# A change to a kernel

A Trainium2 kernel in raw Bass. Each change is traced through the code before it is run; then its result is given, and at the end why.

## The inputs

From the reference program:

~~~python
D_MODEL = 1024
BATCH = 1
SEQ = 1024
DEPTH = 2
N_MIXERS = 2
HEAD_DIM = 64
N_ATTN_HEADS = D_MODEL // (2 * HEAD_DIM)
ATTN_QK_DIM = 2 * N_ATTN_HEADS * HEAD_DIM
ATTN_V_DIM = N_ATTN_HEADS * 2 * HEAD_DIM
NA_HEADS = D_MODEL // HEAD_DIM
GRID_W = 64
NA_KH = 8
NA_KW = 16
D_FF = 2816
CONV_W = 3
Q_BLOCK = 128
LN_EPS = 1e-5
RMS_EPS = 1e-5
kernel_name = "hybrid_diffattn_natten_convffn_deepnorm"
_drawn_inputs = setup_inputs
def setup_inputs(seed: int = 0) -> dict:
    key = jax.random.key(seed)
    ks = jax.random.split(key, 20)
    n_a = (DEPTH + 1) // 2
    n_b = DEPTH // 2
    beta = (8.0 * DEPTH) ** -0.25
    sd = D_MODEL ** -0.5
    nrm = jax.random.normal
    x = nrm(ks[0], (BATCH, SEQ, D_MODEL), jnp.float32)
    attn_w_qk = nrm(ks[1], (n_a, D_MODEL, 2 * ATTN_QK_DIM), jnp.float32) * sd
    attn_w_v = nrm(ks[2], (n_a, D_MODEL, ATTN_V_DIM), jnp.float32) * (sd * beta)
    attn_w_qkv = jnp.concatenate([attn_w_qk, attn_w_v], axis=-1)
    attn_w_o = nrm(ks[3], (n_a, ATTN_V_DIM, D_MODEL), jnp.float32) * (ATTN_V_DIM ** -0.5 * beta)
    attn_lambda = nrm(ks[4], (n_a, 4, HEAD_DIM), jnp.float32) * 0.1
    attn_subln_g = 1.0 + 0.02 * nrm(ks[5], (n_a, 2 * HEAD_DIM), jnp.float32)
    na_dim = NA_HEADS * HEAD_DIM
    na_w_qk = nrm(ks[6], (n_b, D_MODEL, 2 * na_dim), jnp.float32) * sd
    na_w_v = nrm(ks[7], (n_b, D_MODEL, na_dim), jnp.float32) * (sd * beta)
    na_w_qkv = jnp.concatenate([na_w_qk, na_w_v], axis=-1)
    na_b_qkv = 0.01 * nrm(ks[8], (n_b, 3 * na_dim), jnp.float32)
    na_rpb = 0.05 * nrm(ks[9], (n_b, NA_HEADS, 2 * NA_KH - 1, 2 * NA_KW - 1), jnp.float32)
    na_w_o = nrm(ks[10], (n_b, na_dim, D_MODEL), jnp.float32) * (na_dim ** -0.5 * beta)
    na_b_o = 0.01 * nrm(ks[11], (n_b, D_MODEL), jnp.float32)
    ffn_w_in = nrm(ks[12], (DEPTH, D_MODEL, 2 * D_FF), jnp.float32) * (sd * beta)
    ffn_b_in = 0.01 * nrm(ks[13], (DEPTH, 2 * D_FF), jnp.float32)
    ffn_conv_w = nrm(ks[14], (DEPTH, CONV_W, 2 * D_FF), jnp.float32) * (CONV_W ** -0.5)
    ffn_conv_b = 0.01 * nrm(ks[15], (DEPTH, 2 * D_FF), jnp.float32)
    ffn_w_out = nrm(ks[16], (DEPTH, D_FF, D_MODEL), jnp.float32) * (D_FF ** -0.5 * beta)
    ffn_b_out = 0.01 * nrm(ks[17], (DEPTH, D_MODEL), jnp.float32)
    ln_g = 1.0 + 0.02 * nrm(ks[18], (DEPTH, 2, D_MODEL), jnp.float32)
    ln_b = 0.02 * nrm(ks[19], (DEPTH, 2, D_MODEL), jnp.float32)
    return {"x": x, "attn_w_qkv": attn_w_qkv, "attn_w_o": attn_w_o,
            "attn_lambda": attn_lambda, "attn_subln_g": attn_subln_g,
            "na_w_qkv": na_w_qkv, "na_b_qkv": na_b_qkv, "na_rpb": na_rpb,
            "na_w_o": na_w_o, "na_b_o": na_b_o,
            "ffn_w_in": ffn_w_in, "ffn_b_in": ffn_b_in, "ffn_conv_w": ffn_conv_w,
            "ffn_conv_b": ffn_conv_b, "ffn_w_out": ffn_w_out, "ffn_b_out": ffn_b_out,
            "ln_g": ln_g, "ln_b": ln_b}
def setup_inputs(seed=0):
    import zlib
    import numpy as np
    out = dict(_drawn_inputs(seed))
    spreads = {}
    factors = {'attn_lambda': 24.162,
     'attn_subln_g': 8.0,
     'na_b_qkv': 8.0,
     'na_rpb': 49.261,
     'na_b_o': 8.0,
     'ffn_b_in': 25.325,
     'ffn_conv_b': 26.348,
     'ffn_b_out': 5.55}
    for name, (base, spread) in spreads.items():
        noise = np.random.default_rng([zlib.crc32(name.encode()), seed]).standard_normal(out[name].shape)
        drawn = base * np.exp(spread * noise) if base else spread * noise
        out[name] = __import__('jax').numpy.asarray(drawn.astype(out[name].dtype))
    for name, factor in factors.items():
        out[name] = (out[name] * factor).astype(out[name].dtype)
    return out
~~~

## The kernel

This version passes the check below. Parts that the changes do not touch are left out, as marked.

~~~python
import math
from contextlib import ExitStack
import concourse.bass as bass
from concourse import mybir
F32 = mybir.dt.float32
F32R = mybir.dt.float32r
ALU = mybir.AluOpType
ACT = mybir.ActivationFunctionType
P = 128
BANK = 512
LEFT = 48
READY_HEADS = 2
# ... lines 13 to 17 left out
class Mem:
# ... lines 19 to 24 left out
    def sb(self, name, shape, dt=F32):
        return self.ctx.enter_context(self.nc.sbuf_tensor(f"{self.prefix}_{name}", shape, dt))
# ... lines 27 to 31 left out
    def ps(self, name, shape):
        return self.ctx.enter_context(self.nc.psum_tensor(f"{self.prefix}_{name}", shape, F32))
    def sem(self, name):
        self.sems.append(self.nc.alloc_semaphore(f"{self.prefix}_{name}"))
        return self.sems[-1]
def column_tile(w, start):
    return w.rearrange("(k p) n -> p k n", p=P)[:, :, bass.ds(start, P)]
class Prefetch:
    def __init__(self, m, wraw, tiles):
        self.wraw, self.tiles, self.done = wraw, tiles, m.sem("prefetched")
# ... lines 42 to 47 left out
    def wait(self, eng):
        eng.wait_ge(self.done, 16 * len(self.tiles))
class FirstHeads:
    def __init__(self, nc, m, raw, OT, XTh, XTl, tiles, weights, prefetch):
        self.weights, self.prefetch = weights, prefetch
        self.weight_rounded, self.weight_split = m.sem("weight_rounded"), m.sem("weight_split")
        self.nc, self.raw, self.OT, self.XTh, self.XTl, self.tiles = nc, raw, OT, XTh, XTl, tiles
# ... lines 55 to 72 left out
def diff_attention_stage(nc, x, w_qkv, lam_vec, subln_g, rpb, Z, OT, XTh, XTl, ident, S, lambda_init, shared_raw, next_tiles, tail):
    D = w_qkv.shape[0]
    KT = D // P
    DH = 64
    H = D // P
# ... lines 78 to 91 left out
    with ExitStack() as ctx:
        m = Mem(nc, ctx, "da")
        wraw = shared_raw[:].rearrange("p s (k n) -> p s k n", k=KT)
        prefetch = Prefetch(m, shared_raw, next_tiles)
        wh = m.sb("wh", [P, 3, KT, P], F32R)
        wl = m.sb("wl", [P, 3, KT, P], F32R)
# ... lines 98 to 142 left out
        w_in = [m.sem(f"w_in{i}") for i in range(2)]
        w_high, w_low = m.sem("w_high"), m.sem("w_low")
# ... lines 145 to 151 left out
        inverted, scaled, combined = m.sem("inverted"), m.sem("scaled"), m.sem("combined")
        turned, t_high, t_low = m.sem("turned"), m.sem("t_high"), m.sem("t_low")
# ... lines 154 to 236 left out
        def _(pool):
# ... lines 238 to 266 left out
            def double_k(h, before):
                hold(pool, *before, pool_passed)
                for c in range(2):
                    a, b = slice(c * DH, (c + 1) * DH), slice((1 - c) * DH, (2 - c) * DH)
                    hold(pool, stack_high, 4 * h + 2 * c + 1, pool_passed)
                    nc.gpsimd.tensor_scalar(KH[b, c], KH[a, c].bitcast(F32), 1.0, 1.0, ALU.mult, ALU.mult).then_inc(kh_dup, 1)
                    hold(pool, kh_dup, 2 * h + c + 1, pool_passed)
# ... lines 274 to 503 left out
        def _(act):
# ... lines 505 to 510 left out
            def take(h, j):
                act.wait_ge(proj_done, ORDER.index(j) + 1 if isinstance(h, int) and h == 0 else 6 * h + j + 1)
                nc.scalar.activation(raw[:, j // 2, (j % 2) * BANK:(j % 2 + 1) * BANK], bank(h, j)[:], ACT.Copy,
                                     scale=-(DH ** -0.5) if j < 2 else 1.0).then_inc(proj_out, 1)
# ... lines 515 to 627 left out
        def _(dve):
# ... lines 629 to 755 left out
            nc.vector.scalar_tensor_tensor(out=neglam[:], in0=lams[:, 3:4], scalar=-lambda_init, in1=lams[:, 2:3],
                                           op0=ALU.add, op1=ALU.subtract).then_inc(lam_ready, 1)
# ... lines 758 to 761 left out
class Norm:
    EPS = 1e-5
    def __init__(self, nc, m, X, g, b, XTh, XTl, ident, turned_psum, finished, gb=None):
# ... lines 765 to 770 stand in the diff
        self.stats = m.sb("stats", [P, self.D // BANK, 6])
        self.mv = m.sb("mv", [P, TT, 2])
        self.ve = m.sb("ve", [P, TT])
        self.rstd = m.sb("rstd", [P, TT])
# ... lines 775 to 781 left out
        self.gained = m.sem("gained")
        self.scaled = m.sem("scaled")
        self.shifted, self.finished_y = m.sem("shifted"), m.sem("finished_y")
        self.turned = m.sem("turned")
        self.high_done = m.sem("high_done")
        self.low_done = m.sem("low_done")
    def wait_y(self, eng, t):
# ... lines 789 to 795 stand in the diff
    def statistics(self, dve, t):
        nc = self.nc
        for i in range(self.D // BANK):
            nc.vector.bn_stats(self.stats[:, i], self.X[:, t, i * BANK:(i + 1) * BANK]).then_inc(self.stats_done, 1)
# ... lines 800 to 803 left out
    def gain(self, dve, t):
# ... lines 805 to 807 left out
        self.nc.vector.scalar_tensor_tensor(out=x, in0=x, scalar=self.mv[:, t, 0:1], in1=self.gb[:, 0], op0=ALU.subtract,
                                            op1=ALU.mult).then_inc(self.gained, 1)
    def finish(self, dve, t):
        dve.wait_ge(self.gained, t + 1)
        dve.wait_ge(self.rooted, t + 1)
        x = self.X[:, t]
        self.nc.vector.scalar_tensor_tensor(out=x, in0=x, scalar=self.rstd[:, t:t + 1], in1=self.gb[:, 1], op0=ALU.mult,
                                            op1=ALU.add).then_inc(self.finished_y, 1)
# ... lines 816 to 822 left out
    def scale(self, act, t):
        act.wait_ge(self.gained, t + 1)
# ... lines 825 to 831 stand in the diff
        if t in self.turned_over:
            pe.wait_ge(self.low_done, self.turned_over[t] + 1)
        for k in range(self.D // P):
            last = self.nc.tensor.transpose(self.tp[t][:, k], self.X[:, t, k * P:(k + 1) * P], self.ident[:])
        last.then_inc(self.turned, 1)
    def high(self, act, t):
        act.wait_ge(self.turned, t + 1)
        self.nc.scalar.activation(self.XTh[:, :, t * P:(t + 1) * P], self.tp[t][:], ACT.Copy).then_inc(self.high_done, 1)
    def low(self, dve, t):
        dve.wait_ge(self.high_done, t + 1)
        at = (slice(None), slice(None), slice(t * P, (t + 1) * P))
        self.nc.vector.tensor_tensor(out=self.XTl[at], in0=self.tp[t][:], in1=self.XTh[at].bitcast(F32),
                                     op=ALU.subtract).then_inc(self.low_done, 1)
class SpreadNorm(Norm):
    def __init__(self, nc, m, X, g, b, XTh, XTl, ident, turned_psum, finished, gb, gained_at, scratch):
        super().__init__(nc, m, X, g, b, XTh, XTl, ident, turned_psum, finished, gb)
        self.gained_at, self.scratch = gained_at, scratch
        TT = X.shape[1]
# ... lines 850 to 862 left out
    def gain(self, dve, t):
        if t == 0:
            dve.wait_ge(self.gb_in, 32)
        if t >= 4:
            dve.wait_ge(self.scaled, t - 3)
        dve.wait_ge(self.centred, t + 1)
        self.nc.vector.scalar_tensor_tensor(out=self.gained_at[t % 4], in0=self.X[:, t], scalar=self.negmean[:, t:t + 1],
                                            in1=self.gb[:, 0], op0=ALU.add, op1=ALU.mult).then_inc(self.gained, 1)
# ... lines 871 to 874 left out
    def finish(self, dve, t):
        dve.wait_ge(self.gained, t + 1)
        dve.wait_ge(self.rooted, t + 1)
        self.nc.vector.scalar_tensor_tensor(out=self.X[:, t], in0=self.gained_at[t % 4], scalar=self.rstd[:, t:t + 1],
                                            in1=self.gb[:, 1], op0=ALU.mult, op1=ALU.add).then_inc(self.finished_y, 1)
# ... lines 880 to 882 left out
        at = slice(half * BANK, (half + 1) * BANK)
        self.nc.vector.scalar_tensor_tensor(out=self.X[:, t, at], in0=self.gained_at[t % 4][:, at], scalar=self.rstd[:, t:t + 1],
                                            in1=self.gb[:, 1, at], op0=ALU.mult, op1=ALU.add).then_inc(self.finished_y, 1)
    def scale(self, act, t):
        act.wait_ge(self.gained, t + 1)
        act.wait_ge(self.rooted, t + 1)
        self.nc.scalar.activation(self.X[:, t], self.gained_at[t % 4], ACT.Copy, scale=self.rstd[:, t:t + 1]).then_inc(self.scaled, 1)
def output_stage(nc, name, OT, w_o, b_o, x, g, b, X, XTh, XTl, ident, alpha, raw, wh, wl, next_tiles, tail):
    S, D = x.shape
    KT, TT = D // P, S // P
    with ExitStack() as ctx:
        m = Mem(nc, ctx, name)
        prefetch = Prefetch(m, raw, next_tiles)
# ... lines 896 to 902 left out
        FINISHED = (TT - 2, TT - 1)
        norm = Norm(nc, m, X, g, b, XTh, XTl, ident, tp, FINISHED)
        w_in = [m.sem(f"w_in{i}") for i in range(2)]
# ... lines 906 to 910 left out
        w_high, w_low, o_high, o_low = m.sem("w_high"), m.sem("w_low"), m.sem("o_high"), m.sem("o_low")
# ... lines 912 to 914 left out
        TURNS = {4: [0], 5: [1, 2], 6: [3, 4], 7: [5, 6, 7]}
# ... lines 916 to 1000 left out
        def _(act):
            if b_o is not None:
                act.dma_start(bias[:], b_o.rearrange("(o d) -> o d", o=1).to_broadcast([P, D])).then_inc(bias_in, 16)
            for k in range(1, KT):
# ... lines 1005 to 1016 left out
                nc.scalar.activation(XTh[:, k], oraw[:, k % 2], ACT.Copy).then_inc(o_high, 1)
# ... lines 1018 to 1026 left out
        def _(dve):
            dve.wait_ge(tail_high, 1)
            nc.vector.tensor_tensor(out=XTl[:, KT - 1], in0=tail[:], in1=XTh[:, KT - 1].bitcast(F32),
                                    op=ALU.subtract).then_inc(tail_low, 1)
            for k in range(READY_HEADS, KT - 1):
# ... lines 1032 to 1034 left out
                nc.vector.tensor_tensor(out=XTl[:, k], in0=oraw[:, k % 2], in1=XTh[:, k].bitcast(F32),
                                        op=ALU.subtract).then_inc(o_low, 1)
# ... lines 1037 to 1041 left out
            def normed(t):
                dve.wait_ge(summed, t + 1)
                if b_o is not None:
                    if t >= FIRST:
                        if t == FIRST:
                            dve.wait_ge(bias_in, 16)
                        nc.vector.tensor_tensor(out=X[:, t], in0=X[:, t], in1=bias[:], op=ALU.add).then_inc(with_bias, 1)
# ... lines 1049 to 1057 left out
            add(4), normed(3), norm.low(dve, 0)
            add(5), normed(4), norm.low(dve, 1), norm.low(dve, 2), normed(5)
            add(6), normed(6), norm.low(dve, 3), norm.low(dve, 4)
            add(7), normed(7)
# ... lines 1062 to 1068 stand in the diff
    HK = KT // 2
    S = TT * P
    NT = 2 * FT
# ... lines 1072 to 1074 left out
    OUTS = TT * (D // BANK)
    LAST = GROUPS * OUTS
    SLOTS = 4
# ... lines 1078 to 1080 left out
    with ExitStack() as ctx:
        m = Mem(nc, ctx, name)
        prefetch = None if last_layer else Prefetch(m, wraw, next_tiles)
# ... lines 1084 to 1087 left out
        H = m.sb("H", [P, 2, S + 2])
# ... lines 1089 to 1096 left out
        gain_rows = WHf[:, 4:6]
        ph = [m.ps(f"ph{i}", [P, KT, P]) for i in range(2)]
        po = m.ps("po", [P, 4, BANK])
# ... lines 1100 to 1111 stand in the diff
        piece_in = [m.sem(f"piece_in{i}") for i in range(4)]
        quad_sum, quad_high, quad_low = m.sem("quad_sum"), m.sem("quad_high"), m.sem("quad_low")
        down_in = [m.sem(f"down_in{i}") for i in range(2)]
# ... lines 1115 to 1120 left out
        made, kept, u_first, u_done = (m.sem(s) for s in ("made", "kept", "u_first", "u_done"))
        cross_h, main_part, main_h, tapped = (m.sem(s) for s in ("cross_h", "main_part", "main_h", "tapped"))
        conv_link, conv_done, gated, prod_ready, a_high, a_low = (
            m.sem(s) for s in ("conv_link", "conv_done", "gated", "prod_ready", "a_high", "a_low"))
# ... lines 1125 to 1130 stand in the diff
        def a_slot(f):
            return (WH[:, 6 + f % 2], WL[:, 6 + f % 2]) if f < FT - 2 else (WH[:, f - FT + 4], WL[:, f - FT + 4])
        def d_slot(f):
            if f < FT - 2:
                return WDh[:, f % 2], WDl[:, f % 2], WDf[:, f % 2]
            return WH[:, f - FT + 2], WL[:, f - FT + 2], wraw[:, f - FT + 2]
# ... lines 1137 to 1140 left out
        def index(f, j):
            return 7 * (f - PLAIN) + j
# ... lines 1143 to 1159 left out
        def _(sp):
# ... lines 1161 to 1163 left out
            def piece(f, gate, k):
                n = f - PLAIN
                if n:
                    sp.wait_ge(quad_sum, 5 * (n - 1) + (5 if k == 1 else 4))
                    if gate == 0 and k == 1:
                        sp.wait_ge(quad_low, index(f - 1, M3) + 1)
                    if gate == 1 and k == 2:
                        sp.wait_ge(quad_low, index(f - 1, M4) + 1)
# ... lines 1172 to 1178 left out
            def down(f):
                if f == 0:
                    sp.wait_ge(par_turned, 1)
                elif f == 1:
                    sp.wait_ge(biased, TT)
                elif f < FT - 2:
                    sp.wait_ge(down_done, OUTS * (f // 2))
                else:
                    sp.wait_ge(quad_sum, 5 * NS)
                    sp.wait_ge(quad_low, index(FT - 1, M4) + 1)
# ... lines 1189 to 1201 left out
            sp.wait_ge(made, index(FT - 1, M3) + 1)
            norm.load(sp)
            if prefetch:
                sp.wait_ge(down_low, FT)
                prefetch.start(sp)
                prefetch.wait(sp)
            for t in range(TT - 1 if last_layer else TT):
                norm.wait_y(sp, t)
                sp.dma_start(x_out[t * P:(t + 1) * P, :], X[:, t]).then_inc(y_stored[t % 2], 16)
            if last_layer:
                for half in range(2):
                    at = slice(half * BANK, (half + 1) * BANK)
                    sp.wait_ge(norm.finished_y, len(FINISHED) + half)
                    sp.dma_start(x_out[(TT - 1) * P:TT * P, at], X[:, TT - 1, at]).then_inc(y_stored[half], 16)
                sp.wait_ge(y_stored[0], 16 * (TT // 2 + 1))
            else:
                sp.wait_ge(y_stored[0], 16 * (TT // 2))
            sp.wait_ge(y_stored[1], 16 * (TT // 2))
        @block.gpsimd
        def _(pool):
            nc.gpsimd.memset(H[:, :, 0:1], 0.0).then_inc(pads_set, 1)
            nc.gpsimd.memset(H[:, :, S + 1:S + 2], 0.0).then_inc(pads_set, 1)
            def add_bias(t):
                pool.wait_ge(rescaled, t + 1)
                if t == 0:
                    pool.wait_ge(bias_in, 16)
                nc.gpsimd.tensor_tensor(out=X[:, t], in0=X[:, t], in1=bias, op=ALU.add).then_inc(biased, 1)
            def quad_add(f, j):
                n, i = f - PLAIN, index(f, j)
# ... lines 1231 to 1237 left out
            def quad_lower(f, j):
# ... lines 1239 to 1241 left out
                nc.gpsimd.tensor_tensor(out=Rl[:, i % SLOTS], in0=src, in1=Rh[:, i % SLOTS].bitcast(F32),
                                        op=ALU.subtract).then_inc(quad_low, 1)
            def down_lower(f):
                pool.wait_ge(down_high, f + 1)
                high, low, full = d_slot(f)
                nc.gpsimd.tensor_tensor(out=low, in0=full, in1=high.bitcast(F32),
                                        op=ALU.subtract).then_inc(down_low, 1)
# ... lines 1249 to 1271 left out
                down_lower(f)
            norm.set_power(pool)
# ... lines 1274 to 1282 stand in the diff
                if a and half == 0:
                    pe.wait_ge(par_set, 1)
                at = slice(half * BANK, (half + 1) * BANK)
                for k in range(KT):
                    for n, (w, x) in enumerate(((WH, XTh), (WH, XTl), (WL, XTh))):
# ... lines 1288 to 1313 left out
            def multiply(f, j, out):
# ... lines 1315 to 1317 left out
                for k in range(HK):
                    wh, wl = (part[:, i % SLOTS, k * P:(k + 1) * P] for part in (Rh, Rl))
# ... lines 1320 to 1358 left out
            def products(out, r, f0, n, first, last_f):
                t, half = r // 2, r % 2
# ... lines 1361 to 1425 left out
        def _(act):
            nc.scalar.preload_act_table(ACT.Gelu)
            def take(a):
# ... lines 1429 to 1436 left out
                nc.scalar.activation(C[:, parity], flat[parity], ACT.Identity, bias=centre[:, 1, idx:idx + 1],
                                     scale=par[:, 2, idx:idx + 1]).then_inc(up_out, 1)
# ... lines 1439 to 1480 left out
            def centre_tap(f, parity):
# ... lines 1482 to 1485 left out
                nc.scalar.activation(C[:, parity], H[:, parity, 1:S + 1], ACT.Identity, bias=par[:, 4, idx:idx + 1],
                                     scale=par[:, 2, idx:idx + 1]).then_inc(tapped, 1)
# ... lines 1488 to 1504 left out
            for t in range(4, TT):
                nc.scalar.activation(X[:, t], X[:, t], ACT.Copy, scale=alpha).then_inc(rescaled, 1)
# ... lines 1507 to 1546 left out
            for t in range(TT):
                norm.square(act, t)
                if 1 <= t <= 4:
                    norm.scale(act, t - 1)
# ... lines 1551 to 1556 stand in the diff
                for half in range(2):
                    dve.wait_ge(mix_high, 2 * c + half + 1)
                    at = slice(2 * half, 2 * half + 2)
                    high, low = places[c]
                    nc.vector.tensor_tensor(out=low[:, at], in0=po[:, at], in1=high[:, at].bitcast(F32),
                                            op=ALU.subtract).then_inc(mix_low, 1)
            def add(r):
                t, half = r // 2 % TT, r % 2
# ... lines 1565 to 1583 left out
            def low(f):
                dve.wait_ge(a_high, f + 1)
                high, out = a_slot(f)
                nc.vector.tensor_tensor(out=out, in0=C[:, 0], in1=high.bitcast(F32), op=ALU.subtract).then_inc(a_low, 1)
            def sum_u(f):
                n = f - PLAIN
                dve.wait_ge(made, index(f, M1) + 1)
# ... lines 1591 to 1598 left out
                nc.vector.tensor_tensor(out=U, in0=P11, in1=part[:, 0], op=ALU.subtract).then_inc(u_first, 1)
                dve.wait_ge(kept, 2 * n + 2)
                dve.wait_ge(u_first, n + 1)
                nc.vector.tensor_tensor(out=U, in0=U, in1=part[:, 1], op=ALU.subtract).then_inc(u_done, 1)
# ... lines 1603 to 1647 left out
            for f in range(PLAIN, FT):
# ... lines 1649 to 1673 left out
                if f % 2 == 0 and f < FT - 2:
                    done = OUTS * (f // 2 - 1)
                    left(f, 0)
                    if f == 2:
                        dve.wait_ge(biased, TT)
# ... lines 1679 to 1692 left out
            def add_last(r):
                t, half = r // 2, r % 2
                at = X[:, t, half * BANK:(half + 1) * BANK]
                dve.wait_ge(down_done, LAST + r + 1)
                nc.vector.tensor_tensor_reduce(out=at, in0=last_bank(r), in1=at, scale=1.0, scalar=0.0, op0=ALU.add, op1=ALU.add,
                                               accum_out=norm.sums[:, t, half:half + 1]).then_inc(added, 1)
            for t in range(TT):
# ... lines 1700 to 1703 left out
                norm.gain(dve, t)
                norm.variance(dve, t)
                for u in ENDS[t]:
                    if u < TT - 1 or not last_layer:
                        norm.finish(dve, u)
                    else:
                        for half in range(2):
# ... lines 1711 to 1718 stand in the diff
    H = D // P
    ROWS = S // GW
    QT = S // P
    STEPS = 2 * QT
    TURNS = STEPS + 2
# ... lines 1724 to 1729 left out
    def start(r):
        return min(max(r - KH_ // 2, 0), ROWS - KH_)
    lows = [start(2 * qt) for qt in range(QT)]
    wraps = [start(2 * qt + 1) != start(2 * qt) for qt in range(QT)]
    WRAP0 = wraps.index(True)
    WRAPS = sum(wraps)
    with ExitStack() as ctx:
# ... lines 1737 to 1744 stand in the diff
        KH = m.sb("KH", [P, 2, S], F32R)
        KL = m.sb("KL", [P, 2, S], F32R)
        V = m.sb("V", [P, QT, 2, 2, DH], F32R)
        Vx = m.sb("Vx", [P, WRAPS, 2, 2, DH], F32R)
        B = m.sb("B", [P, 2, DR, GW])
        BI = m.sb("BI", [P, 2, KH_, GW])
# ... lines 1751 to 1765 left out
        w_in = [m.sem(f"w_in{i}") for i in range(2)]
        w_high, w_low = m.sem("w_high"), m.sem("w_low")
# ... lines 1768 to 1777 left out
        scored, biased, exped, inverted, scaled = (m.sem(x) for x in ("scored", "biased", "exped", "inverted", "scaled"))
        turned, t_high, t_low, vx_ready = m.sem("turned"), m.sem("t_high"), m.sem("t_low"), m.sem("vx_ready")
# ... lines 1780 to 1785 left out
        def t_index(h, s):
            return TURNS * h + (s if s < 2 else s + 2)
        def v_index(h, part):
            return TURNS * h + 2 + part
        def halves(c):
            return slice(c * DH, (c + 1) * DH), slice((1 - c) * DH, (2 - c) * DH)
        def back(h, s, n):
            return (h, s - n) if s >= n else (h - 1, s - n + STEPS)
# ... lines 1794 to 1800 stand in the diff
                    sp.wait_ge(biased, STEPS * h - QT * (1 - c))
                for r in range(2):
                    z = Z[bass.ds(2 * h + c, 1), 1 - r:1 - r + DR, GW - 1:GW - 1 + GW * (P - 1)]
                    sp.dma_start(B[r * GW:(r + 1) * GW, c],
                                 z.rearrange("o d (g w) -> g (o d) w", w=P - 1)[:, :, 0:GW]).then_inc(table_in[c], 16)
# ... lines 1806 to 1809 left out
            sp.dma_start(brow[:], b_qkv.rearrange("(t p) -> t p", p=P)).then_inc(b_in, 16)
# ... lines 1811 to 1815 left out
            for h in range(H):
# ... lines 1817 to 1827 left out
                if h + 2 < H:
                    load(h + 2, 1)
# ... lines 1830 to 1836 stand in the diff
                        sp.wait_ge(o_stored[i], 16 * 2 * READY_HEADS)
                    ready.load(sp)
            prefetch.wait(sp)
            for i in range(2):
                sp.wait_ge(o_stored[i], 16 * 2 * (H - 1))
        @block.gpsimd
        def _(pool):
# ... lines 1844 to 1852 stand in the diff
            def table(h, c):
                pool.wait_ge(table_in[c], 32 * (h + 1))
                if h:
                    pool.wait_ge(biased, STEPS * h - QT * (1 - c))
                nc.gpsimd.tensor_tensor(out=B[:, c], in0=colmask[:].unsqueeze(1).to_broadcast([P, DR, GW]), in1=B[:, c],
                                        op=ALU.subtract).then_inc(table_step, 1)
# ... lines 1859 to 1868 left out
            def scale(h, s):
                b = s % 4
                pool.wait_ge(inverted, STEPS * h + s + 1)
                nc.gpsimd.tensor_scalar(E[:, b], E[:, b], rden[:, b:b + 1], 1.0, ALU.mult, ALU.mult).then_inc(scaled, 1)
            def double_k(h, c, sem, value):
                a, b = halves(c)
                pool.wait_ge(sem, value)
                pool.wait_ge(stack_high[c], 2 * h + 1)
                nc.gpsimd.tensor_scalar(KH[b, c], KH[a, c].bitcast(F32), 1.0, 1.0, ALU.mult, ALU.mult).then_inc(kh_dup[c], 1)
                pool.wait_ge(kh_dup[c], h + 1)
# ... lines 1879 to 1884 left out
            def cross_v(h, s):
                pool.wait_ge(t_low, v_index(h, 1) + 1)
                pool.wait_ge(scaled, STEPS * h + s + 1)
# ... lines 1888 to 1898 left out
            for r in range(2):
                low, high = colmask[r * GW:(r + 1) * GW, 0:GW - KW], colmask[r * GW:(r + 1) * GW, KW:GW]
                step(nc.gpsimd.affine_select(out=low, in_=low, compare_op=ALU.is_ge, fill=MASK, base=KW // 2,
                                             pattern=[[1, GW - KW]], channel_multiplier=-1))
                step(nc.gpsimd.affine_select(out=high, in_=high, compare_op=ALU.is_ge, fill=MASK,
                                             base=KW // 2 - 1 - KW, pattern=[[-1, GW - KW]], channel_multiplier=1))
            step(nc.gpsimd.memset(QZ[:].bitcast(F32), 0.0))
# ... lines 1906 to 1912 stand in the diff
                for s in range(STEPS):
                    scale(h, s)
                    if s == 1:
                        double_k(h, 1, scaled, STEPS * h + s + 1)
# ... lines 1917 to 1929 left out
                    if s == 13 and h + 1 < H:
                        double_k(h + 1, 0, scaled, STEPS * h + s + 1)
# ... lines 1932 to 1935 left out
                ready.low(pool, k)
        @block.tensor
# ... lines 1938 to 1947 stand in the diff
                        pe.wait_ge(proj_out, j - 1)
# ... lines 1949 to 1957 stand in the diff
                if i0 + n == 3 * KT:
                    last.then_inc(proj_done, 1)
            def score(h, s):
                c, qt = s // QT, s % QT
                lo = lows[qt] * GW
# ... lines 1963 to 1983 left out
            def turn(h, s):
                i = t_index(h, s)
                pe.wait_ge(scaled, STEPS * h + s + 1)
# ... lines 1987 to 1990 left out
                last.then_inc(turned, 1)
            def turn_v(h, part):
# ... lines 1993 to 1999 left out
                last.then_inc(turned, 1)
# ... lines 2001 to 2046 left out
            nc.tensor.transpose(pb[1][:, 0:3 * H], brow[:], ident[0:3 * H, 0:3 * H]).then_inc(b_turned, 1)
            for j in range(1, 6):
                project(0, j, 0, 3 * KT)
            for h in range(H):
                done = 0
                for s in range(STEPS):
# ... lines 2053 to 2065 left out
                    elif h + 1 < H:
                        project(h + 1, done // (3 * KT), done % (3 * KT), CHUNKS[s])
                        done += CHUNKS[s]
            for s in range(4):
                if s < 2:
                    turn(*back(H, s, 2))
# ... lines 2072 to 2082 stand in the diff
            nc.scalar.activation(bq[:, 0], bq[:, 0], ACT.Copy, scale=-(DH ** -0.5)).then_inc(b_scaled, 1)
            act.wait_ge(b_scaled, 1)
            def take(h, j):
                act.wait_ge(proj_done, 6 * h + j + 1)
                nc.scalar.activation(raw[:, j // 2, (j % 2) * BANK:(j % 2 + 1) * BANK], bank(h, j)[:], ACT.Identity,
                                     bias=bq[:, j // 2, h:h + 1],
                                     scale=-(DH ** -0.5) if j < 2 else 1.0).then_inc(proj_out, 1)
            def high(h, s):
                step, i = STEPS * h + s, t_index(h, s)
                act.wait_ge(turned, i + 1)
                if step >= 3:
                    act.wait_ge(pv_done, step - 2)
                nc.scalar.activation(PT[:, step % 3, :, 0], tb[i % 2][:], ACT.Copy).then_inc(t_high, 1)
            def high_v(h, part):
                i = v_index(h, part)
                act.wait_ge(turned, i + 1)
                if h and part == 0:
                    act.wait_ge(pv_done, STEPS * h)
                nc.scalar.activation(V[:, part * KB:(part + 1) * KB, :, 0],
                                     tb[i % 2][:].rearrange("p k (c d) -> p k c d", c=2), ACT.Copy).then_inc(t_high, 1)
            def take_o(h, s):
# ... lines 2104 to 2108 left out
                nc.scalar.activation(otmp[:, 0:n], pb[pair % 2][DH:P, 0:n], ACT.Copy).then_inc(o_half, 1)
            def stacks(h, c):
# ... lines 2111 to 2115 left out
                nc.scalar.activation(KH[a, c], raw[a, 1], ACT.Copy).then_inc(stack_high[c], 1)
                nc.scalar.activation(QS[a, c], raw[a, 0], ACT.Copy).then_inc(stack_high[c], 1)
# ... lines 2118 to 2161 left out
        def _(dve):
            def low(h, s):
                step, i = STEPS * h + s, t_index(h, s)
                dve.wait_ge(t_high, i + 1)
                nc.vector.tensor_tensor(out=PT[:, step % 3, :, 1], in0=tb[i % 2][:],
                                        in1=PT[:, step % 3, :, 0].bitcast(F32), op=ALU.subtract).then_inc(t_low, 1)
            def low_v(h, part):
                i, at = v_index(h, part), slice(part * KB, (part + 1) * KB)
                dve.wait_ge(t_high, i + 1)
                nc.vector.tensor_tensor(out=V[:, at, :, 1], in0=tb[i % 2][:].rearrange("p k (c d) -> p k c d", c=2),
                                        in1=V[:, at, :, 0].bitcast(F32), op=ALU.subtract).then_inc(t_low, 1)
# ... lines 2173 to 2191 left out
            def stacks(h, c):
                a, b = halves(c)
                dve.wait_ge(stack_high[c], 2 * h + 2)
                nc.vector.tensor_tensor(out=QS[b, c], in0=raw[a, 0], in1=QS[a, c].bitcast(F32),
                                        op=ALU.subtract).then_inc(stack_low[c], 1)
                nc.vector.tensor_tensor(out=KL[a, c], in0=raw[a, 1], in1=KH[a, c].bitcast(F32),
# ... lines 2198 to 2205 stand in the diff
            for h in range(H):
                for s in range(STEPS):
                    c, qt = s // QT, s % QT
                    step = STEPS * h + s
                    d0 = lows[qt] - 2 * qt + 6
                    bias = BI[:, c] if wraps[qt] else B[:, c, d0:d0 + KH_]
# ... lines 2212 to 2236 left out
def build(nc, x, attn_w_qkv, attn_w_o, attn_lambda, attn_subln_g, na_w_qkv, na_b_qkv, na_rpb, na_w_o, na_b_o,
          ffn_w_in, ffn_b_in, ffn_conv_w, ffn_conv_b, ffn_w_out, ffn_b_out, ln_g, ln_b, out):
    _, S, D = x.shape
    GW, KROWS, KCOLS = 64, 8, 16
# ... lines 2241 to 2244 left out
    OT = nc.dram_tensor("heads_t", [D, S], F32, kind="Internal").ap()
    x1 = nc.dram_tensor("x_mid", [S, D], F32, kind="Internal").ap()
    Z = nc.dram_tensor("rpb_rows", [na_rpb.shape[1], na_rpb.shape[2], GW * P], F32, kind="Internal").ap()
    with ExitStack() as ctx:
        XTh = ctx.enter_context(nc.sbuf_tensor("XTh", [P, D // P, S], F32R))
        XTl = ctx.enter_context(nc.sbuf_tensor("XTl", [P, D // P, S], F32R))
# ... lines 2251 to 2256 stand in the diff
        diff_attention_stage(nc, x_dram, attn_w_qkv[0], attn_lambda[0], attn_subln_g[0], na_rpb[0], Z, OT, XTh, XTl,
                             ident, S, lambda_init, raw, first_rows[0], tail)
# ... lines 2259 to 2265 stand in the diff
                WHf = nc.alloc_sbuf_tensor_at(f"WHf{i}", [P, D // P, D], F32, offset=nc.sbuf_base - 4 * D // P * D)
                WL = layer.enter_context(nc.sbuf_tensor(f"WL{i}", [P, D // P, D], F32R))
                output_stage(nc, f"wo{i}", OT, (attn_w_o, na_w_o)[i][0], (None, na_b_o[0])[i], (x_dram, x1)[i],
# ... lines 2269 to 2275 stand in the diff
    import numpy as np
    import concourse.bacc as bacc
    from concourse.bass_utils import run_bass_kernel_spmd
# ... lines 2279 to 2288 left out
~~~

## The check

Each version is built for the chip and then run in the instruction-level simulator with its race detector on. The run must end, and the outputs must be finite and agree with the reference within bounds. A version can fail by a data race, a semaphore race, a deadlock, NaN or inf, wrong values, a read of memory that it has not written, or a refusal by the build. The simulator fills memory that was never written with NaN and refuses most reads of bytes that still belong to an earlier tile.

## Change 1, to the kernel above

~~~diff
--- before.py
+++ after.py
@@ -765,6 +765,7 @@
         self.nc, self.X, self.g, self.b = nc, X, g, b
         self.XTh, self.XTl, self.ident, self.finished = XTh, XTl, ident, finished
         TT, self.D = X.shape[1:]
+        self.shared = [t for t in range(TT) if t not in finished]
         self.tp = [turned_psum[t % len(turned_psum)] for t in range(TT)]
         self.turned_over = {t: t - len(turned_psum) for t in range(len(turned_psum), TT)}
         self.gb = m.sb("gb", [P, 2, self.D]) if gb is None else gb
@@ -789,7 +790,7 @@
         if t in self.finished:
             eng.wait_ge(self.finished_y, self.finished.index(t) + 1)
         else:
-            eng.wait_ge(self.shifted, t + 1)
+            eng.wait_ge(self.shifted, self.shared.index(t) + 1)
     def load(self, sp):
         for i, v in enumerate((self.g, self.b)):
             sp.dma_start(self.gb[:, i], v.rearrange("(o d) -> o d", o=1).to_broadcast([P, self.D])).then_inc(self.gb_in, 16)
@@ -825,7 +826,7 @@
         act.wait_ge(self.rooted, t + 1)
         self.nc.scalar.activation(self.X[:, t], self.X[:, t], ACT.Copy, scale=self.rstd[:, t:t + 1]).then_inc(self.scaled, 1)
     def shift(self, pool, t):
-        pool.wait_ge(self.scaled, t + 1)
+        pool.wait_ge(self.scaled, self.shared.index(t) + 1)
         self.nc.gpsimd.tensor_tensor(out=self.X[:, t], in0=self.X[:, t], in1=self.gb[:, 1], op=ALU.add).then_inc(self.shifted, 1)
     def turn(self, pe, t):
         self.wait_y(pe, t)
@@ -1062,7 +1063,7 @@
             for t in range(5, TT):
                 norm.low(dve, t)
 def ffn_stage(nc, name, w_in_d, b_in, conv_w, conv_b, w_out, b_out, g, b, x_out, X, XTh, XTl, ident, alpha, last_layer,
-              wraw, WH, WL, WHf, next_tiles):
+              wraw, WH, WL, WHf, next_tiles, first_w):
     D = w_in_d.shape[0]
     FF = w_out.shape[0]
     KT, TT, FT = D // P, X.shape[1], FF // P
@@ -1100,12 +1101,12 @@
         flat = [ph[i][:].rearrange("p k n -> p (k n)") for i in range(2)]
         P11, P12, P21, P22 = (flat[i][:, h * BANK:(h + 1) * BANK] for i in range(2) for h in range(2))
         U = po[:, 3]
-        FINISHED = (4, 5, 6, 7)
+        FINISHED = (4, 5, 6, 7) if last_layer else (4, 5, 7)
         gained_at = [C[:, i] for i in range(2)] + [H[:, i, 1:S + 1] for i in range(2)]
         norm = SpreadNorm(nc, m, X, g, b, XTh, XTl, ident, ph, FINISHED, gain_rows, gained_at, part[:].rearrange("p a n -> p (a n)"))
-        TURNS = {4: [0], 5: [1], 6: [2, 3], 7: [4, 5, 6, 7]}
-        ENDS = {t: [] for t in range(TT)} | ({6: [4, 5], 7: [6, 7]} if last_layer else {5: [4], 6: [5], 7: [6, 7]})
-        LOWS = {4: [0], 5: [1], 6: [2, 3], 7: [4, 5, 6, 7]}
+        TURNS = {4: [], 5: [0, 1], 6: [2, 3], 7: [4, 5, 6, 7]}
+        ENDS = {t: [] for t in range(TT)} | ({6: [4, 5], 7: [6, 7]} if last_layer else {5: [4], 6: [5], 7: []})
+        LOWS = TURNS
         for u in (5, 6):
             norm.tp[u] = po[:, 2 * u - 10:2 * u - 8].rearrange("p a (k n) -> p (a k) n", n=P)
         norm.turned_over = {2: 0, 3: 1, 4: 2, 7: 3}
@@ -1125,6 +1126,7 @@
         down_done, added = m.sem("down_done"), m.sem("added")
         rescaled, biased = m.sem("rescaled"), m.sem("biased")
         y_stored = [m.sem(f"y_stored{i}") for i in range(2)]
+        first_high, first_low = m.sem("first_high"), m.sem("first_low")
         block = ctx.enter_context(nc.Block())
         EARLY = 8
         POOL_BIAS = 6
@@ -1274,9 +1276,18 @@
             pool.wait_ge(norm.gb_in, 32)
             for t in range(TT):
                 if 2 <= t <= 5:
-                    pool.wait_ge(norm.gained, t + 1)
+                    if t < 5:
+                        pool.wait_ge(norm.gained, t + 1)
                     norm.shift(pool, t - 2)
+                if t == 6 and not last_layer:
+                    pool.wait_ge(first_high, 1)
+                    pool.wait_ge(y_stored[1], 16)
+                    pool.wait_ge(norm.turned, 2)
+                    nc.gpsimd.tensor_tensor(out=first_w[:, 0, 1], in0=wraw[:, 0].rearrange("p (k n) -> p k n", k=KT),
+                                            in1=first_w[:, 0, 0].bitcast(F32), op=ALU.subtract).then_inc(first_low, 1)
                 norm.root(pool, t)
+                if t == 6 and not last_layer:
+                    norm.shift(pool, t)
         @block.tensor
         def _(pe):
             def up_plain(a, half):
@@ -1551,6 +1562,17 @@
                 if t >= 4 and not last_layer:
                     for u in LOWS[t]:
                         norm.high(act, u)
+                if t == 5 and not last_layer:
+                    prefetch.wait(act)
+                    act.wait_ge(y_stored[0], 16)
+                    nc.scalar.activation(first_w[:, 0, 0], wraw[:, 0].rearrange("p (k n) -> p k n", k=KT),
+                                         ACT.Copy).then_inc(first_high, 1)
+                if t == 6 and not last_layer:
+                    act.wait_ge(y_stored[0], 32)
+                    act.wait_ge(norm.turned, 3)
+                    nc.scalar.activation(first_w[:, 1, 0], wraw[:, 1].rearrange("p (k n) -> p k n", k=KT),
+                                         ACT.Copy).then_inc(first_high, 1)
+                    norm.scale(act, t)
         @block.vector
         def _(dve):
             def mix_lower(c):
@@ -1711,8 +1733,10 @@
                             norm.finish_half(dve, u, half)
                 if t >= 4 and not last_layer:
                     for u in LOWS[t]:
+                        if u == 5:
+                            norm.finish(dve, TT - 1)
                         norm.low(dve, u)
-def neighbourhood_stage(nc, w_qkv, b_qkv, Z, OT, XTh, XTl, ident, S, GW, KH_, KW, shared_raw, next_tiles, tail):
+def neighbourhood_stage(nc, w_qkv, b_qkv, Z, OT, XTh, XTl, ident, S, GW, KH_, KW, shared_raw, next_tiles, tail, first_w):
     D = w_qkv.shape[0]
     KT = D // P
     DH = 64
@@ -1737,8 +1761,8 @@
         m = Mem(nc, ctx, "na")
         wraw = shared_raw[:].rearrange("p s (k n) -> p s k n", k=KT)
         prefetch = Prefetch(m, shared_raw, next_tiles)
-        wh = m.sb("wh", [P, 3, KT, P], F32R)
-        wl = m.sb("wl", [P, 3, KT, P], F32R)
+        m.sb("w_place", [P, 3, 2, KT, P], F32R)
+        wh, wl = first_w[:, :, 0], first_w[:, :, 1]
         raw = m.sb("raw", [P, 3, S])
         QS = m.sb("QS", [P, 2, S], F32R)
         QZ = m.sb("QZ", [P, 2, WRAPS, 2, P], F32R)
@@ -1794,7 +1818,8 @@
         @block.sync
         def _(sp):
             def load(h, j):
-                sp.wait_ge(w_low, 3 * h + 1 if j == 2 else 3 * h - j)
+                if h or j < 2:
+                    sp.wait_ge(w_low, 3 * h if j == 2 else 3 * h - j - 1)
                 sp.dma_start(wraw[:, j % 2], column_tile(w_qkv, h * P + j * D)).then_inc(w_in[j % 2], 16)
             def load_table(h, c):
                 if h:
@@ -1830,7 +1855,7 @@
                 if h + 1 < H:
                     store(h, 1)
                 if h + 2 == H:
-                    sp.wait_ge(w_low, 3 * H)
+                    sp.wait_ge(w_low, 3 * H - 1)
                     prefetch.start(sp)
                     sp.wait_ge(stack_low[1], 2 * H)
                     for i in range(2):
@@ -1844,9 +1869,9 @@
             def split(h, j):
                 pool.wait_ge(w_in[j % 2], 16 * (2 * h + j // 2) if j % 2 == 0 else 16 * h)
                 pool.wait_ge(proj_done, 6 * h + 2 * j - 4)
-                pool.wait_ge(w_low, 3 * h + j)
+                pool.wait_ge(w_low, 3 * h + j - 1)
                 nc.gpsimd.tensor_scalar(wh[:, j], wraw[:, j % 2], 1.0, 1.0, ALU.mult, ALU.mult).then_inc(w_high, 1)
-                pool.wait_ge(w_high, 3 * h + j + 1)
+                pool.wait_ge(w_high, 3 * h + j - 1)
                 nc.gpsimd.tensor_tensor(out=wl[:, j], in0=wraw[:, j % 2], in1=wh[:, j].bitcast(F32),
                                         op=ALU.subtract).then_inc(w_low, 1)
             tables = [0]
@@ -1906,7 +1931,7 @@
             for c in range(2):
                 table(0, c)
             split(1, 0)
-            double_k(0, 0, w_low, 4)
+            double_k(0, 0, w_low, 3)
             pad_q(0, 0)
             split(1, 1)
             for h in range(H):
@@ -1938,10 +1963,8 @@
         def _(pe):
             def project(h, j, i0, n):
                 if i0 == 0:
-                    if h == 0 and j == 0:
-                        pe.wait_ge(w_high, 1)
-                    elif j % 2 == 0:
-                        pe.wait_ge(w_low, 3 * h + j // 2 + 1)
+                    if j % 2 == 0 and (h or j):
+                        pe.wait_ge(w_low, 3 * h + j // 2)
                     if h:
                         pe.wait_ge(proj_out, 6 * h + j)
                     elif j >= 2:
@@ -1949,9 +1972,7 @@
                 out = bank(h, j)
                 t0 = (j % 2) * BANK
                 for i in range(i0, i0 + n):
-                    k, p = (i % KT, i // KT) if h == 0 and j == 0 else (i // 3, i % 3)
-                    if h == 0 and j == 0 and i == 2 * KT:
-                        pe.wait_ge(w_low, 1)
+                    k, p = i // 3, i % 3
                     w, x = ((wh, XTh), (wh, XTl), (wl, XTh))[p]
                     last = nc.tensor.matmul(out[:], w[:, j // 2, k], x[:, k, t0:t0 + BANK], start=(i == 0),
                                             stop=(i == 3 * KT - 1))
@@ -2072,11 +2093,9 @@
                 weigh(*back(H, s, 4))
         @block.scalar
         def _(act):
-            for j in range(3):
-                if j == 2:
-                    nc.scalar.preload_act_table(ACT.Exp)
-                    act.wait_ge(w_in[0], 16)
-                nc.scalar.activation(wh[:, j], wraw[:, j % 2], ACT.Copy).then_inc(w_high, 1)
+            nc.scalar.preload_act_table(ACT.Exp)
+            act.wait_ge(w_in[0], 16)
+            nc.scalar.activation(wh[:, 2], wraw[:, 0], ACT.Copy).then_inc(w_high, 1)
             act.wait_ge(b_turned, 1)
             nc.scalar.activation(bq[:].rearrange("p j h -> p (j h)"), pb[1][:, 0:3 * H], ACT.Copy).then_inc(b_set, 1)
             act.wait_ge(b_set, 1)
@@ -2198,8 +2217,9 @@
                                         op=ALU.subtract).then_inc(stack_low[c], 1)
                 dve.wait_ge(stack_low[c], 2 * h + 2)
                 nc.vector.tensor_copy(KL[b, c], KL[a, c].bitcast(F32)).then_inc(kl_dup[c], 1)
-            for j in range(3):
-                dve.wait_ge(w_high, j + 1)
+            for j in range(1, 3):
+                if j == 2:
+                    dve.wait_ge(w_high, 1)
                 nc.vector.tensor_tensor(out=wl[:, j], in0=wraw[:, j % 2], in1=wh[:, j].bitcast(F32),
                                         op=ALU.subtract).then_inc(w_low, 1)
             stacks(0, 0)
@@ -2251,6 +2271,7 @@
         tail = nc.alloc_sbuf_tensor_at("last_head", [P, S], F32, offset=nc.sbuf_base - 4 * S * (D // P - TAIL_SLOT))
         raw = ctx.enter_context(nc.sbuf_tensor("raw_weights", [P, 2, D], F32))
         ident = ctx.enter_context(nc.sbuf_tensor("ident", [P, P], F32))
+        first_w = nc.alloc_sbuf_tensor_at("first_w", [P, 3, 2, D // P, P], F32R, offset=nc.sbuf_base)
         first_rows = [[w[0][k * P:(k + 1) * P, :] for k in range(2)] for w in (attn_w_o, na_w_o)]
         first_up = [[column_tile(w, gate * ffn_w_out.shape[1]) for gate in range(2)] for w in (ffn_w_in[0], ffn_w_in[1])]
         first_qk = [column_tile(na_w_qkv[0], j * D) for j in range(2)]
@@ -2259,7 +2280,7 @@
         for i in range(depth):
             if i == 1:
                 neighbourhood_stage(nc, na_w_qkv[0], na_b_qkv[0], Z, OT, XTh, XTl, ident, S, GW, KROWS, KCOLS, raw,
-                                    first_rows[1], tail)
+                                    first_rows[1], tail, first_w)
             with ExitStack() as layer:
                 X = layer.enter_context(nc.sbuf_tensor(f"X{i}", [P, S // P, D], F32))
                 WH = layer.enter_context(nc.sbuf_tensor(f"WH{i}", [P, D // P, D], F32R))
@@ -2269,7 +2290,7 @@
                              ln_g[i, 0], ln_b[i, 0], X, XTh, XTl, ident, alpha, raw, WH, WL, first_up[i], tail)
                 ffn_stage(nc, f"ff{i}", ffn_w_in[i], ffn_b_in[i], ffn_conv_w[i], ffn_conv_b[i], ffn_w_out[i], ffn_b_out[i],
                           ln_g[i, 1], ln_b[i, 1], (x1, out_dram)[i], X, XTh, XTl, ident, alpha, i == depth - 1, raw, WH,
-                          WL, WHf, first_qk)
+                          WL, WHf, first_qk, first_w)
 _INS = ["x", "attn_w_qkv", "attn_w_o", "attn_lambda", "attn_subln_g", "na_w_qkv", "na_b_qkv", "na_rpb", "na_w_o",
         "na_b_o", "ffn_w_in", "ffn_b_in", "ffn_conv_w", "ffn_conv_b", "ffn_w_out", "ffn_b_out", "ln_g", "ln_b"]
 def kernel(**inputs):
~~~

### Trace

1. The hunks in order:
- `Norm`: adds `shared`. `wait_y` and `shift` now index `shifted` and `scaled` by `shared.index(t)`.
- `ffn_stage` constants: layer 0 `FINISHED` becomes (4,5,7). `TURNS`, `ENDS` and `LOWS` are rearranged. New semaphores are `first_high` and `first_low`.
- ffn pool: drops the `gained` wait at t=5. At t=6 in layer 0 it writes `first_w[:, 0, 1]`, then runs `shift(6)`.
- ffn scalar: writes `first_w[:, 0, 0]` at t=5 and `first_w[:, 1, 0]` at t=6, then runs `scale(6)`.
- ffn vector: `finish(7)` moves in front of `low(5)`.
- `neighbourhood_stage`: `wh` and `wl` become views of `first_w`. One high step comes from scalar and two low steps from vector, so `w_low` and `w_high` constants shift.
- `build`: `first_w` is placed at `nc.sbuf_base`, just after `ident`.

2. Addresses. `first_w` is [P,3,2,8,128] fp32, 24576 bytes per partition. In layer 0 the next tensor at that base is `X0`, [P,8,1024], with 4096 bytes per row block t. So `first_w[:,0,0]` is X[:,0], `[:,0,1]` is X[:,1], `[:,1,0]` is X[:,2], `[:,1,1]` is X[:,3], and `[:,2]` is X[:,4:6]. In the neighbourhood stage `w_place` is the first printed allocation of the same size, replacing two 12288-byte tensors. It covers the same bytes, and the total does not grow.

3. Layer 0 indices. `shared` = [0,1,2,3,6]. Scale increments run 0,1,2,3 (at t=1..4), then 6 at t=6, so `shift(6)` waits `scaled >= 5`, which matches. `wait_y(6)` waits `shifted >= 5`, which matches. `finished_y` increments come from 4, 5, 7, and `wait_y(7)` asks 3. Layer 1 gives `shared` = [0..3] and `output_stage` gives [0..5], where the index equals t. These counts close.

4. Is there a cycle around t=5 to 7? Vector at t=5 runs gain(5), finish(4), low(0), low(1). The lows need scalar high(0) and high(1), which precede scalar's new prefetch wait. PE turn(0) and turn(1) need shift 0 and 1, done by pool at t=2 and 3. Scalar t=5 then waits for prefetch and store 0; SP reaches store 0 after `prefetch.wait(sp)`, whose start needs only `down_low >= FT`.
Pool t=6 waits `first_high >= 1`, store 1 and turned 2, all available. Root(6) follows. Scalar t=6 waits turned 3 (turn(2) needs low(0)) and store 2, then scale(6) needs rooted 7, which pool has given. Pool shift(6) needs that scale. Vector t=7 runs low(4), finish(7), low(5); finish(7) needs rooted 8, after shift(6). PE turn(7) needs finished 3, and low_done 4 from low(3). No cycle appears in the printed lines.

5. Does gain(6) or gain(7) overwrite a slot in use? gain(6) writes slot 2 after `scaled >= 3`; gain(7) writes slot 3 after `scaled >= 4`. Scale(6) reads slot 2 on scalar after `gained >= 7`, and nothing later writes that slot. Slots 0 and 1 hold 4 and 5 until finish. The dropped `gained` wait at pool t=5 protects nothing in shift(3), which reads and writes X[:,3] after `scaled >= 4`.

6. Neighbourhood counts. Vector raises `w_low` to 1 (j=1) and 2 (j=2); split(1,0) makes 3. `load(1,0)` waits 2, `load(1,1)` waits 1, `load(1,2)` waits 3: each slot has been consumed. `project(0,2)` waits 1, `project(0,4)` waits 2, `project(1,0)` waits 3. Scalar raises `w_high` to 1; split(1,0) raises it to 2, and its wait is 3+0-1=2. `double_k(0, 0, w_low, 3)` matches split(1,0). The total is 2+3(H-1)=3H-1, matching the prefetch gate. `load(0,2)` needs no wait, because slot 0 was consumed in the preceding ffn block.

7. Operands. The gpsimd subtract has SBUF operands only, and the scalar copies are SBUF to SBUF. `wraw[:,0]` and `wraw[:,1]` carry `first_qk` tiles from the prefetch. Scalar waits for that prefetch directly; pool inherits it through `first_high`. PE and vector consume `first_w` in the later block. The exact ordering at the end of a block is in unseen builder code, but X, XTh and the prefetched raw weights already cross stages that way.

8. What protects the overwritten X blocks? Readers of X[:,0] are the transpose and the store. The transpose closes: scalar has passed high(1), hence turned 2, and pool and the second scalar copy wait `norm.turned` 2 and 3. The store is guarded by `act.wait_ge(y_stored[0], 16)`.
The stores are `sp.dma_start(x_out[...], X[:, t]).then_inc(y_stored[t % 2], 16)`, so stores 0, 2, 4, 6 share `y_stored[0]` and stores 1, 3, 5, 7 share `y_stored[1]`.

9. Can store 2 be in flight beside store 0 when scalar waits for 16? SP does `norm.wait_y(sp, 2)`, meaning `shifted >= 3`, then issues; between stores 0 and 2 no wait on `y_stored` is printed. shift(2) runs at pool t=4 after scale(2) at scalar t=3. Scalar's wait sits at t=5, so nothing holds store 2 back until it. Both DMAs may therefore be outstanding, each adding 16.
The Trainium skill's page on DMA states that completion is not FIFO per issuing engine, that two DMAs in flight sharing one semaphore can let an intermediate wait pass before the earlier one has landed, and that each in-flight slot needs its own semaphore. Thus 16 can be met by increments of store 2 while store 0 still reads X[:,0].

10. The same question for the other two waits. Pool `wait_ge(y_stored[1], 16)` guards X[:,1]; store 3 needs only `shifted >= 4`, from shift(3) at pool t=5, before this wait. So stores 1 and 3 can both meet it. Scalar `wait_ge(y_stored[0], 32)` guards X[:,2]; store 4 needs finish(4), at vector t=5, and may be out too. All three are alike.

11. Did the old code have this pattern on `y_stored`? Its printed waits are final totals (`16 * (TT // 2)` and the last-layer 80), which only the full set of increments can meet. Elsewhere, `w_in` and `table_in` reissue only after the previous fill is consumed. The intermediate threshold on `y_stored` is thus new with this change. Could `turned` order the store instead? No: transposes and SP stores both follow `shifted` independently.

12. Weighing: addresses, neighbourhood counts, normalisation order and slot reuse hold on the printed lines. The fault is the intermediate waits on `y_stored`, which increments of different outstanding stores can meet. It is a semaphore fault first, with an overwrite of X under the store as its consequence. The remaining doubt is whether the simulator's detector treats stores on one SP queue as completing in order. The forecast is a semaphore race at `y_stored[0] >= 16`.

Verdict before the run: it fails with a semaphore race (chance of passing: 30 in 100).

### Result

The version failed with a semaphore race.

~~~text
SemaphoreRace: SP (I-4227) increments semaphore 158:ff0_y_stored0 from 16 to 32 and is not ordered after Activation (I-9473)'s wait for it >= 16, which can be met by SP (I-4223) (incremented it to 16) and also by this update: on hardware the wait may pass after either.
~~~

## Trying a fix

Steps 9 and 10 found it: I-4223 and I-4227 fit stores 0 and 2, and I-9473 is scalar's wait for 16 on `ff0_y_stored0`. Stores 2, 3 and 4 must follow the earlier counts on their semaphores, so SP waits before each; no new semaphore is needed.

~~~diff
--- before.py
+++ after.py
@@ -1210,4 +1210,6 @@
             for t in range(TT - 1 if last_layer else TT):
                 norm.wait_y(sp, t)
+                if 2 <= t <= 4 and not last_layer:
+                    sp.wait_ge(y_stored[t % 2], 16 * (t // 2))
                 sp.dma_start(x_out[t * P:(t + 1) * P, :], X[:, t]).then_inc(y_stored[t % 2], 16)
             if last_layer:
~~~

SP waits for 16, 16 and 32 before stores 2, 3 and 4, so each increment that scalar or pool does not count follows those it does. Each wait needs only stores already issued, so it adds no cycle, and the final totals stay 64. No semaphore or space is added. The main risk is a second fault hidden by the first, in the overlay on X or in left-out lines. Chance of passing: 85 in 100.

The patched version passed the check.

The run confirms that the waits close the reported race, and no other fault showed; the patched version was not run on a chip. It cures the fault. It gives up overlap: SP issues stores 2, 3 and 4 only after store 0, 1 or 2 has landed. "Stores 2, 3 and 4 must follow" holds only while they share semaphores: with one semaphore per store, they need not.

## Why change 1 failed

A wait for a count is safe when every increment that it does not count is ordered after the wait, or after the increments that it counts; otherwise the later store can fill the count. The Trainium skill's page on DMA engines gives the hardware reason. Before the change, the printed waits on `y_stored` were full totals, 64 or 80.

A chip could be harmed: increments from DMA engines that have finished their share of store 2 could release scalar while another engine still reads its share of X[:, 0] for store 0, corrupting `x_mid` (not run).

The trace in hindsight. The forecast of the trace was right. Steps 9 and 10 decided it. Step 11's totals recount: 16·4 = 64, and 16·5 = 80 in the last layer. The result settles the doubt of step 12 for this wait: the detector does not take the increments of these two stores on one semaphore as ordered, although SP issued both. The two sibling waits of step 10, pool's on `y_stored[1]` and scalar's at 32, are not named in the message; the patched version orders the later stores for both, through SP's waits before stores 3 and 4. Step 7 rested on unseen builder code for the order at a block's end.

To carry over. When a wait counts only some of the increments that several DMAs make on a shared semaphore, check that every increment it does not count is ordered after the wait or after the increments it counts; if one is not, give the DMAs semaphores of their own, or order the later DMA so, for example by letting the issuing engine wait for the earlier count before it issues that DMA.
